# A change to a kernel

A Trainium2 kernel in Tile. Each change is traced through the code before it is run; then its result is given, and at the end why.

## The reference

~~~python
import math
import jax, jax.numpy as jnp
from jax import lax
import numpy as np
D_MODEL = 1024
BATCH = 1
SEQ = 1024
DEPTH = 1
CHUNK = 64
MIX_W = D_MODEL
FOX_W = MIX_W // 2
LRU_W = MIX_W - FOX_W
FOX_HEADS = 8
FOX_HD = FOX_W // FOX_HEADS
LRU_BLOCKS = 8
LRU_BW = LRU_W // LRU_BLOCKS
LRU_C = 8.0
CONV_K = 4
D_FF = 4 * D_MODEL
Q_BLOCK = 128
LN_EPS = 1e-5
DN_ALPHA = (2.0 * DEPTH) ** 0.25
DN_BETA = (8.0 * DEPTH) ** -0.25
Q_OFF = 0
K_OFF = Q_OFF + FOX_W
V_OFF = K_OFF + FOX_W
LX_OFF = V_OFF + FOX_W
LG_OFF = LX_OFF + LRU_W
FG_OFF = LG_OFF + LRU_W
IN_COLS = FG_OFF + FOX_HEADS
kernel_name = "fox_rglru_macaron_deepnorm_block"
def layer_norm(x, g, b):
    xf = x.astype(jnp.float32)
    mu = jnp.mean(xf, axis=-1, keepdims=True)
    var = jnp.mean(jnp.square(xf - mu), axis=-1, keepdims=True)
    y = (xf - mu) * lax.rsqrt(var + LN_EPS) * g.astype(jnp.float32) + b.astype(jnp.float32)
    return y.astype(x.dtype)
def swiglu(x, w_gate, w_up, w_down):
    return (jax.nn.silu(x @ w_gate) * (x @ w_up)) @ w_down
def forgetting_attention(q, k, v, fg_logit):
    seq = q.shape[1]
    scale = 1.0 / math.sqrt(FOX_HD)
    cum = jnp.cumsum(jax.nn.log_sigmoid(fg_logit.astype(jnp.float32)), axis=1)
    cum = cum.transpose(0, 2, 1)
    qh = q.transpose(0, 2, 1, 3)
    kh = k.transpose(0, 2, 1, 3)
    vh = v.transpose(0, 2, 1, 3)
    outs = []
    for i in range(seq // Q_BLOCK):
        q0, q1 = i * Q_BLOCK, (i + 1) * Q_BLOCK
        s = jnp.einsum('bhqd,bhkd->bhqk', qh[:, :, q0:q1], kh[:, :, :q1],
                       preferred_element_type=jnp.float32) * scale
        s = s + cum[:, :, q0:q1, None] - cum[:, :, None, :q1]
        mask = jnp.arange(q0, q1)[:, None] >= jnp.arange(q1)[None, :]
        s = jnp.where(mask, s, -1e30)
        p = jax.nn.softmax(s, axis=-1).astype(vh.dtype)
        outs.append(jnp.einsum('bhqk,bhkd->bqhd', p, vh[:, :, :q1]))
    return jnp.concatenate(outs, axis=1)
def causal_depthwise_conv(u, w, b):
    y = lax.conv_general_dilated(u, w[:, None, :], window_strides=(1,), padding=[(CONV_K - 1, 0)],
                                 dimension_numbers=('NWC', 'WIO', 'NWC'),
                                 feature_group_count=u.shape[-1])
    return y + b
def _lin_rec_combine(c1, c2):
    a1, b1 = c1
    a2, b2 = c2
    return a1 * a2, a2 * b1 + b2
def rg_lru(u, wa, ba, wx, bx, lam):
    bsz, seq, width = u.shape
    ub = u.reshape(bsz, seq, LRU_BLOCKS, LRU_BW)
    r = jax.nn.sigmoid(jnp.einsum('bshi,hij->bshj', ub, wa) + ba).reshape(bsz, seq, width)
    gi = jax.nn.sigmoid(jnp.einsum('bshi,hij->bshj', ub, wx) + bx).reshape(bsz, seq, width)
    log_a = -LRU_C * r.astype(jnp.float32) * jax.nn.softplus(-lam.astype(jnp.float32))
    a = jnp.exp(log_a)
    bterm = jnp.sqrt(-jnp.expm1(2.0 * log_a)) * (gi * u).astype(jnp.float32)
    _, h = lax.associative_scan(_lin_rec_combine, (a, bterm), axis=1)
    return h.astype(u.dtype)
def setup_inputs(seed: int = 0) -> dict:
    key = jax.random.key(seed)
    ks = iter(jax.random.split(key, 32))
    f32 = jnp.float32
    def nrm(shape, scale):
        return jax.random.normal(next(ks), shape, f32) * scale
    d_in, d_ff = D_MODEL ** -0.5, D_FF ** -0.5
    x = jax.random.normal(next(ks), (BATCH, SEQ, D_MODEL), f32)
    w_in = nrm((DEPTH, D_MODEL, IN_COLS), d_in)
    w_in = w_in.at[:, :, V_OFF:V_OFF + FOX_W].multiply(DN_BETA)
    a0 = jax.random.uniform(next(ks), (DEPTH, LRU_W), f32, 0.9, 0.999)
    p = a0 ** (1.0 / LRU_C)
    lru_lambda = jnp.log(p) - jnp.log1p(-p)
    return {
        "x": x,
        "ffn1_w_gate": nrm((DEPTH, D_MODEL, D_FF), d_in),
        "ffn1_w_up": nrm((DEPTH, D_MODEL, D_FF), d_in),
        "ffn1_w_down": nrm((DEPTH, D_FF, D_MODEL), d_ff * DN_BETA),
        "ln1_g": 1.0 + nrm((DEPTH, D_MODEL), 0.02),
        "ln1_b": nrm((DEPTH, D_MODEL), 0.02),
        "w_in": w_in,
        "b_forget": 3.0 + nrm((DEPTH, FOX_HEADS), 0.1),
        "conv_w": nrm((DEPTH, CONV_K, LRU_W), CONV_K ** -0.5),
        "conv_b": nrm((DEPTH, LRU_W), 0.02),
        "rg_wa": nrm((DEPTH, LRU_BLOCKS, LRU_BW, LRU_BW), LRU_BW ** -0.5),
        "rg_ba": nrm((DEPTH, LRU_BLOCKS, LRU_BW), 0.02),
        "rg_wx": nrm((DEPTH, LRU_BLOCKS, LRU_BW, LRU_BW), LRU_BW ** -0.5),
        "rg_bx": nrm((DEPTH, LRU_BLOCKS, LRU_BW), 0.02),
        "lru_lambda": lru_lambda,
        "w_out": nrm((DEPTH, MIX_W, D_MODEL), (MIX_W ** -0.5) * DN_BETA),
        "ln2_g": 1.0 + nrm((DEPTH, D_MODEL), 0.02),
        "ln2_b": nrm((DEPTH, D_MODEL), 0.02),
        "ffn2_w_gate": nrm((DEPTH, D_MODEL, D_FF), d_in),
        "ffn2_w_up": nrm((DEPTH, D_MODEL, D_FF), d_in),
        "ffn2_w_down": nrm((DEPTH, D_FF, D_MODEL), d_ff * DN_BETA),
        "ln3_g": 1.0 + nrm((DEPTH, D_MODEL), 0.02),
        "ln3_b": nrm((DEPTH, D_MODEL), 0.02),
    }
def reference(x, ffn1_w_gate, ffn1_w_up, ffn1_w_down, ln1_g, ln1_b, w_in, b_forget,
              conv_w, conv_b, rg_wa, rg_ba, rg_wx, rg_bx, lru_lambda, w_out,
              ln2_g, ln2_b, ffn2_w_gate, ffn2_w_up, ffn2_w_down, ln3_g, ln3_b):
    bsz, seq, _ = x.shape
    for l in range(DEPTH):
        x = layer_norm(DN_ALPHA * x + 0.5 * swiglu(x, ffn1_w_gate[l], ffn1_w_up[l], ffn1_w_down[l]),
                       ln1_g[l], ln1_b[l])
        z = x @ w_in[l]
        q = z[..., Q_OFF:Q_OFF + FOX_W].reshape(bsz, seq, FOX_HEADS, FOX_HD)
        k = z[..., K_OFF:K_OFF + FOX_W].reshape(bsz, seq, FOX_HEADS, FOX_HD)
        v = z[..., V_OFF:V_OFF + FOX_W].reshape(bsz, seq, FOX_HEADS, FOX_HD)
        fg = z[..., FG_OFF:FG_OFF + FOX_HEADS] + b_forget[l]
        fox = forgetting_attention(q, k, v, fg).reshape(bsz, seq, FOX_W)
        u = causal_depthwise_conv(z[..., LX_OFF:LX_OFF + LRU_W], conv_w[l], conv_b[l])
        rec = rg_lru(u, rg_wa[l], rg_ba[l], rg_wx[l], rg_bx[l], lru_lambda[l])
        lru = jax.nn.gelu(z[..., LG_OFF:LG_OFF + LRU_W]) * rec
        mix = jnp.concatenate([fox, lru], axis=-1) @ w_out[l]
        x = layer_norm(DN_ALPHA * x + mix, ln2_g[l], ln2_b[l])
        x = layer_norm(DN_ALPHA * x + 0.5 * swiglu(x, ffn2_w_gate[l], ffn2_w_up[l], ffn2_w_down[l]),
                       ln3_g[l], ln3_b[l])
    return x
_drawn_inputs = setup_inputs
def setup_inputs(seed=0):
    import zlib
    import numpy as np
    out = dict(_drawn_inputs(seed))
    spreads = {}
    factors = {'ln1_g': 2.671,
     'b_forget': 64.0,
     'rg_ba': 30.05,
     'rg_bx': 28.697,
     'ln2_g': 2.831,
     'ln2_b': 2.847,
     'ln3_g': 7.538,
     'ln3_b': 7.769}
    for name, (base, spread) in spreads.items():
        noise = np.random.default_rng([zlib.crc32(name.encode()), seed]).standard_normal(out[name].shape)
        drawn = base * np.exp(spread * noise) if base else spread * noise
        out[name] = __import__('jax').numpy.asarray(drawn.astype(out[name].dtype))
    for name, factor in factors.items():
        out[name] = (out[name] * factor).astype(out[name].dtype)
    return out
~~~

## The kernel

This version passes the check below. Parts that the changes do not touch are left out, as marked.

~~~python
import math
from contextlib import ExitStack, contextmanager
import concourse.bass as bass
import concourse.tile as tile
from concourse import mybir
from concourse._compat import with_exitstack
from concourse.masks import make_identity
F32 = mybir.dt.float32
F32R = mybir.dt.float32r
I32 = mybir.dt.int32
AF = mybir.ActivationFunctionType
ALU = mybir.AluOpType
PSUM = bass.MemoryType.PSUM
DRAM = bass.MemoryType.DRAM
P = 128
D = 1024
T = 1024
FF = 4096
KT = D // P
NT = T // P
H = 512
FOX = 512
HEADS = 8
Q_OFF, K_OFF, V_OFF, LX_OFF, LG_OFF, FG_OFF = 0, 512, 1024, 1536, 2048, 2560
ALPHA = 2.0 ** 0.25
EPS = 1e-5
VW = 256 + 2 * HEADS
PRODUCTS = {
# ... lines 29 to 36 left out
GELU_C = math.sqrt(2.0 / math.pi)
def f32(ap):
    return ap.bitcast(F32)
class Block:
    def __init__(self, ctx, tc):
# ... lines 42 to 44 left out
        def pool(name, bufs=1, **kw):
            return ctx.enter_context(tc.tile_pool(name=name, bufs=bufs, **kw))
# ... lines 47 to 52 left out
        self.ident = self.const.tile([P, P], F32, name="ident")
        make_identity(nc, self.ident)
        self.eps = self.const.tile([P, 1], F32, name="eps")
        nc.vector.memset(self.eps, EPS)
    @contextmanager
    def pool(self, name, bufs=1, **kw):
        with self.tc.tile_pool(name=self.nm(name), bufs=bufs, reuse_waits="tile", **kw) as p:
            yield p
    @contextmanager
    def banks(self):
        with self.pool("bank", 8, space=PSUM) as ps:
            yield lambda: ps.tile([P, H], F32, tag="b", name=self.nm("b"))
    def fetch(self, dst, src):
        if self.fetched is None:
            self.fetched = self.nc.sync.dma_start(dst, src)
        else:
            with self.tc.issue_after(self.fetched.ins):
                self.fetched = self.nc.sync.dma_start(dst, src)
    def row(self):
        return self.rowp.tile([P, D], F32, tag="row", name=self.nm("row"))
    def rows(self):
        r = {i: self.row() for i in (4, 5, 6, 7, 0, 1, 2, 3)}
        return [r[i] for i in range(NT)]
    def open_acc(self, src, half):
        if half == 0:
            self.acc = self.rows()
        for i in range(4 * half, 4 * half + 4):
            self.fetch(self.acc[i], src[i * P:(i + 1) * P, :])
            self.scale_acc(i)
    def scale_acc(self, i):
        self.nc.gpsimd.tensor_scalar(self.acc[i], self.acc[i], ALPHA, 1.0, op0=ALU.mult, op1=ALU.mult)
    @contextmanager
    def psum(self):
        with self.pool("psS", 2, space=PSUM) as self.psS, self.pool("psA", 4, space=PSUM) as self.psA:
            yield
    def nm(self, s):
        self.n += 1
        return f"{s}_{self.n}"
    def s_tile(self):
        return self.psS.tile([P, 2, H], F32, tag="s", name=self.nm("s"))
    def s_banks(self):
        s = self.s_tile()
        return iter([s[:, 0, :], s[:, 1, :]]).__next__
    def a_tile(self):
        return self.psA.tile([P, H], F32, tag="a", name=self.nm("a"))
    def raw(self, shape):
        return self.rawp.tile(shape, F32, tag="raw", name=self.nm("raw"))
    def split(self, src, shape, pool, tag):
        nc = self.nc
        hi = pool.tile(shape, F32R, tag=tag, name=self.nm("hi"))
        lo = pool.tile(shape, F32R, tag=tag, name=self.nm("lo"))
        nc.scalar.copy(hi, src)
        nc.vector.tensor_tensor(lo, src, f32(hi), ALU.subtract)
        return hi, lo
    def split_ws(self, src, k):
        hi, lo = (self.wsp.tile([P, 4 * VW], F32R, tag="ws", name=self.nm("w"))[:, 0:D].rearrange("p (k c) -> p k c", k=k) for _ in range(2))
        self.nc.scalar.copy(hi, src)
        self.nc.vector.tensor_tensor(lo, src, f32(hi), ALU.subtract)
        return hi, lo
    def mm3(self, out, lhs, rhs, first, last):
        mm = self.nc.tensor.matmul
        (ah, al), (bh, bl) = lhs, rhs
        mm(out, ah, bh, start=first, stop=False)
        mm(out, ah, bl, start=False, stop=False)
        mm(out, al, bh, start=False, stop=last)
    def open_xT(self, pool, half):
        self.xT[half] = [[pool.tile([P, 4, H], F32R, tag=f"w{2 * n + l}", name=self.nm("xT")) for l in range(2)] for n in range(2)]
    def x_parts(self, half, k):
        return tuple(t[:, k % 4, :] for t in self.xT[half][k // 4])
    def to_xT(self, i, in_s):
        nc = self.nc
        cols = slice((i % 4) * P, (i % 4 + 1) * P)
        bank = self.s_banks() if in_s else self.a_tile
        for half in range(2):
            xh, xl = (t[:, :, cols] for t in self.xT[i // 4][half])
            pt = self.transposed(self.acc[i], half, bank)
            nc.scalar.copy(xh, pt)
            self.mark = nc.vector.tensor_tensor(xl, pt, f32(xh), ALU.subtract)
        self.scale_acc(i)
    def load_gb(self, g, b, gb):
        for j, v in enumerate((g, b)):
            self.fetch(gb[:, j, :], bass.AP(tensor=v.tensor, offset=v.offset, ap=[[0, P], [1, D]]))
        self.nc.gpsimd.tensor_scalar(gb[:, 0, :], gb[:, 0, :], -1.0, 1.0, op0=ALU.mult, op1=ALU.mult)
        return gb
    def layer_norm(self, i, gb):
        nc, v = self.nc, self.nc.vector
        a = self.acc[i]
        st = self.small.tile([P, 2, 6], F32, tag="st", name=self.nm("st"))
        for j in range(2):
            v.bn_stats(st[:, j, :], a[:, j * H:(j + 1) * H])
        s = self.small.tile([P, 8], F32, tag="ln", name=self.nm("ln"))
        mv, sd, y, w = s[:, 0:2], s[:, 2:3], s[:, 3:4], s[:, 4:5]
        v.bn_aggr(mv, st)
        v.scalar_tensor_tensor(a, a, mv[:, 0:1], gb[:, 0, :], op0=ALU.subtract, op1=ALU.mult)
        nc.scalar.activation(sd, mv[:, 1:2], AF.Sqrt, bias=self.eps)
        v.tensor_scalar(w, mv[:, 1:2], EPS, 0.5, op0=ALU.add, op1=ALU.mult)
        v.reciprocal(y, sd)
        v.scalar_tensor_tensor(w, y, w, y, op0=ALU.mult, op1=ALU.mult)
        v.scalar_tensor_tensor(y, w, 1.5, y, op0=ALU.subtract, op1=ALU.mult)
        if i < NT - 1:
            nc.scalar.activation(a, a, AF.Copy, scale=y)
            nc.gpsimd.tensor_tensor(a, a, gb[:, 1, :], ALU.add)
        else:
            v.scalar_tensor_tensor(a, a, y, gb[:, 1, :], op0=ALU.mult, op1=ALU.add)
    def project(self, out, w, half, wsl=slice(0, P)):
        for k in range(KT):
            self.mm3(out, (w[0][:, k, wsl], w[1][:, k, wsl]), self.x_parts(half, k), k == 0, k == KT - 1)
    def down_tile(self, i, f_tiles, scale, halves=(0, 1)):
        ts = slice(i * P, (i + 1) * P)
        for d in halves:
            ds = slice(d * H, (d + 1) * H)
            pa = self.a_tile()
            for n, (h, w) in enumerate(f_tiles):
                self.mm3(pa, tuple(v[:, ts] for v in h), tuple(v[:, ds] for v in w), n == 0, n == len(f_tiles) - 1)
            self.nc.vector.scalar_tensor_tensor(self.acc[i][:, ds], pa, scale, self.acc[i][:, ds], op0=ALU.mult, op1=ALU.add)
    def down(self, f_tiles, scale, gb=None, after=None):
        for i in range(NT):
            self.down_tile(i, f_tiles, scale)
            if gb is not None:
                self.layer_norm(i, gb)
                if 2 <= i < 6:
                    after(i - 2)
        if gb is not None:
            for i in range(4, NT):
                after(i)
    def open_blocks(self, pool, names):
        for n in names:
            t = tuple(pool.tile([P, KT if n == "1" else 4, H], F32R, name=self.nm("A" + n)) for _ in range(2))
            if n == "1":
                self.A["11"] = tuple(v[:, 0:4, :] for v in t)
                self.A["12"] = tuple(v[:, 4:KT, :] for v in t)
            else:
                self.A[n] = t
    def transposed(self, rows, half, bank):
        pt = bank()
        for k in range(4):
            c = (4 * half + k) * P
            self.nc.tensor.transpose(pt[:, k * P:(k + 1) * P], rows[:, c:c + P], self.ident)
        return pt.rearrange("p (k t) -> p k t", t=P)
    def block_parts(self, name, j, src, eng=None):
        hi, lo = (t[:, :, j * P:(j + 1) * P] for t in self.A[name])
        self.nc.scalar.copy(hi, src)
        (eng or self.nc.vector).tensor_tensor(lo, src, f32(hi), ALU.subtract)
    def blocks_1(self, j, rows, bank):
        for half, name in enumerate(("11", "12")):
            self.block_parts(name, j, self.transposed(rows, half, bank))
    def blocks_2(self, rows, bank, tmp):
        nc, v = self.nc, self.nc.vector
        r1, r2 = rows[0:4], rows[4:NT]
        t21, s = [], []
        for j in range(4):
            t21.append(tmp())
            s.append(tmp())
            nc.scalar.copy(t21[j], self.transposed(r2[j], 0, bank))
            a22 = self.transposed(r2[j], 1, bank)
# ... lines 208 to 220 left out
    def gate_up(self, wg, wu, h_d, rows, bank, tp, wsp, aside=None):
        nc, v = self.nc, self.nc.vector
        A = self.A
        views = [w.rearrange("(k p) f -> p k f", p=P) for w in (wg, wu)]
        def block(dt=F32):
            return wsp.tile([P, 4, P], dt, tag="ws", name=self.nm("ws"))
        def weights(pair, n, w):
# ... lines 228 to 230 left out
            b21, b22 = r[:, 4:KT, 0:P], r[:, 4:KT, P:]
            def parts(src):
                hi, lo = block(F32R), block(F32R)
                nc.scalar.copy(hi, src)
                v.tensor_tensor(lo, src, f32(hi), ALU.subtract)
                return hi, lo
            def less(x, y):
                t = tp.tile([P, 4, P], F32, tag="t", name=self.nm("t"))
                v.tensor_tensor(t, x, y, ALU.subtract)
                return t
# ... lines 241 to 262 left out
        def halves(n):
            t = [self.row() for _ in range((n + 1) // 2)]
            return [t[k // 2][:, k % 2 * H:(k % 2 + 1) * H] for k in range(n)]
        class Matrix:
            def __init__(m):
                m.w = {}
                m.p1, m.p5 = halves(2)
            def product(m, n, a):
                x = bank()
                for k in range(4):
                    self.mm3(x, tuple(t[:, k, :] for t in m.w[n]), tuple(t[:, k, :] for t in A[a]), k == 0, k == 3)
                return x
            def one(m):
                nc.scalar.copy(m.p1, m.product("11", "11"))
            def two(m):
                v.tensor_tensor(m.c[0], m.product("21", "12"), m.p1, ALU.add)
            def five(m):
                nc.scalar.copy(m.p5, m.product("t1", "s1"))
            def six(m):
                v.tensor_tensor(m.u, m.product("t2", "s2"), m.p1, ALU.add)
                v.tensor_tensor(m.c[1], m.u, m.p5, ALU.add)
            def three(m):
                v.tensor_tensor(m.c[1], m.product("22", "s4"), m.c[1], ALU.add)
            def seven(m):
                v.tensor_tensor(m.u, m.product("t3", "s3"), m.u, ALU.add)
                v.tensor_tensor(m.c[3], m.u, m.p5, ALU.add)
            def four(m):
                v.tensor_tensor(m.c[2], m.product("t4", "22"), m.u, ALU.add)
            def four_alone(m):
                nc.scalar.copy(m.c[2], m.product("t4", "22"))
            def seven_four(m):
                m.seven()
                v.tensor_tensor(m.c[2], m.c[2], m.u, ALU.add)
        def silu(g):
            for t in g:
                nc.scalar.activation(t, t, AF.Silu)
        for pair in range(FF // P // 2):
# ... lines 300 to 332 left out
            else:
                for x in w:
                    list(x)
                for m in (gate, up):
                    for step in ("one", "two", "five", "six", "three", "seven", "four"):
                        getattr(m, step)()
                    if m is gate:
                        silu(gate.c)
            def finish(pair=pair, gate=gate, up=up, h=h, u=u, s5=s5):
                for x, y in zip(up.c, gate.c):
                    v.tensor_tensor(x, x, y, ALU.mult)
                a11, a12, a21, a22 = up.c
                v.tensor_tensor(s5, a11, a12, ALU.add)
                v.tensor_tensor(u[:, 0:H], a11, a22, ALU.add)
                v.tensor_tensor(u[:, H:], a21, a22, ALU.add)
                v.tensor_tensor(a21, a21, a11, ALU.subtract)
                v.tensor_tensor(a12, a12, a22, ALU.subtract)
                d = h_d[pair // 4][:, pair % 4].rearrange("r p t -> p r t")
                for n, t in enumerate((*h, u)):
                    nc.gpsimd.dma_start(d[:, 2 * n:2 * n + 2], t.rearrange("p (r t) -> p r t", r=2))
                return nc.gpsimd.dma_start(d[:, 6], s5)
# ... lines 354 to 359 left out
    def down_ffn(self, wd, h_d, ln, order, vp, wp, finish, src, hooks, tail, after=None):
        nc, v = self.nc, self.nc.vector
        NQ, last = FF // P // 8, len(order) - 1
        wd_v = wd.rearrange("(q two p) d -> two p q d", two=2, p=P)
        with self.pool("dn_gb") as gp, self.pool("dn_b") as bp, self.pool("dn_t", 3) as tp:
# ... lines 365 to 367 left out
            def load(slot):
                if slot >= NQ * len(order):
                    return
                n, q = divmod(slot, NQ)
                idx, (b, c, _), _ = PRODUCTS[order[n]]
                for name in (b, c):
                    if name and (name, q) not in blocks:
                        t = blocks[name, q] = homes[name].tile([P, 4, H], F32, tag=f"w{q}", name=self.nm("wd"))
                        j = int(name[1]) - 1
                        self.fetch(t, wd_v[int(name[0]) - 1][:, 4 * q:4 * q + 4, j * H:(j + 1) * H])
                raws[slot] = self.raw([P, 4, H])
                self.fetch(raws[slot], h_d[q][idx].rearrange("f p t -> p f t"))
            def parts(src):
                t = self.wsp.tile([P, 4 * VW], F32R, tag="ws", name=self.nm("ws"))
                hi, lo = t[:, 0:H], t[:, H:2 * H]
                nc.scalar.copy(hi, src)
                self.mark = v.tensor_tensor(lo, src, f32(hi), ALU.subtract)
                return hi, lo
            def operands(n, f):
                q, j = divmod(f, 4)
                b, c, op = PRODUCTS[order[n]][1]
                x = parts(raws[NQ * n + q][:, j, :])
                y = blocks[b, q][:, j, :]
                if c:
                    t = tp.tile([P, H], F32, tag="t", name=self.nm("t"))
                    (nc.gpsimd if n == last else v).tensor_tensor(t, y, blocks[c, q][:, j, :], op)
                    y = t
                return x, parts(y)
            def product(n, f, t, x, y):
                self.mm3(banks[n][t], tuple(p[:, t * P:(t + 1) * P] for p in x), y, f == 0, f == 4 * NQ - 1)
            def add(n, t, m, j, sign):
                a = self.acc[4 * m + t][:, j * H:(j + 1) * H]
                v.scalar_tensor_tensor(a, banks[n][t], 0.5 * sign, a, op0=ALU.mult, op1=ALU.add)
            def adds(n, t):
                return [lambda c=c: add(n, t, *c) for c in PRODUCTS[order[n]][2]]
            def norm(i):
                self.layer_norm(i, self.gb)
            def rest():
                with self.tc.issue_after(self.mark.ins):
                    finish()
            def open_gb():
                self.gb = self.load_gb(*ln, gp.tile([P, 2, D], F32, name=self.nm("gb")))
            tasks = {(0, 2): [rest], (0, 8): [lambda: self.open_acc(src, 0)], (3, 8): [open_gb]}
            tasks[1, 8] = [lambda: self.open_acc(src, 1)]
            for n in range(last):
                for t in range(4):
                    tasks[n + 1, 2 + t] = adds(n, t)
            for (n, f), g in hooks(norm).items():
                tasks.setdefault((n, f), []).extend(g)
            for slot in range(2):
                load(slot)
            for n in range(len(order)):
                if n % 2 == 0:
                    banks[n] = [self.a_tile() for _ in range(4)]
# ... lines 422 to 425 left out
                for f in range(4 * NQ):
                    held.append((f, *operands(n, f)))
                    if n < last or f < 4 * NQ - tail:
                        for t in range(4):
                            product(n, f, t, *held[-1][1:])
                        held = []
                    for g in tasks.get((n, f), []):
                        g()
                    if f % 4 == 3:
                        load(NQ * n + f // 4 + 2)
            for t in range(4):
                for f, x, y in held:
                    product(last, f, t, x, y)
                for g in adds(last, t):
                    g()
# ... lines 441 to 443 left out
    def log1p_exp_neg_abs(self, pool, x, shape):
        nc = self.nc
        e, z, z2, s = (pool.tile(shape, F32, name=self.nm("lp")) for _ in range(4))
        nc.scalar.activation(e, x, AF.Abs)
        nc.scalar.activation(e, e, AF.Exp, scale=-1.0)
# ... lines 449 to 458 left out
    def mixer_consts(self, conv_w, conv_b, wa, ba, wx, bx, lam, b_forget, w_in):
        nc, c = self.nc, self.const
        self.cw = c.tile([P, 4, 4], F32, name="cw")
# ... lines 462 to 464 left out
        for nme, v in (("cb", conv_b), ("hba", ba.rearrange("b j -> (b j)")), ("hbx", bx.rearrange("b j -> (b j)")), ("lam", lam)):
            t = c.tile([P, 4], F32, name=nme)
# ... lines 467 to 471 left out
        self.sp2 = c.tile([P, 4], F32, name="sp2")
        self.spm4 = c.tile([P, 4], F32, name="spm4")
# ... lines 474 to 479 left out
        self.gate_raw = c.tile([P, 2, P], F32, name="gate_raw")
        nc.gpsimd.memset(self.gate_raw, 0.0)
        self.bf = c.tile([P, HEADS], F32, name="bf")
        nc.gpsimd.dma_start(self.bf, bass.AP(tensor=b_forget.tensor, offset=b_forget.offset, ap=[[0, P], [1, HEADS]]))
        wr = c.tile([P, KT, HEADS], F32, name="wfr")
        nc.gpsimd.dma_start(wr, w_in.rearrange("(k p) f -> p k f", p=P)[:, :, FG_OFF:FG_OFF + HEADS])
        self.fgz = c.tile([P, HEADS, NT], F32, name="fgz")
        self.wf = wr
        self.tri = c.tile([P, P], F32, name="tri")
        self.ones = c.tile([P, P], F32, name="ones")
        nc.gpsimd.memset(self.ones, 1.0)
        nc.gpsimd.affine_select(self.tri, self.ones, pattern=[[1, P]], compare_op=ALU.is_ge, fill=0.0, base=0, channel_multiplier=-1)
    def gate_w(self, c, tp):
        raw = self.gate_raw
        for n, src in enumerate(self.gate_src):
            for b in range(2):
                self.nc.gpsimd.dma_start(raw[b * 64:(b + 1) * 64, n, b * 64:(b + 1) * 64], src[b, c])
        return self.split(raw, [P, 2, P], tp, "gw")
    def lru(self, c, half, s, tp, mix, state, between):
        nc, v = self.nc, self.nc.vector
        def tmp(tag, shape=(P, H), dt=F32):
            return tp.tile(list(shape), dt, tag=tag, name=self.nm(tag))
        zx = tp.tile([P, H + 3], F32, tag="zx", name=self.nm("zx"))
# ... lines 503 to 507 left out
        if half == 0:
            state["z"] = self.small.tile([P, 3], F32, tag="zc", name=self.nm("zc"))
# ... lines 510 to 514 left out
        nc.scalar.activation(g, g, AF.Tanh, scale=GELU_C)
# ... lines 516 to 543 left out
        if half == 0:
            state["h"] = self.small.tile([P, 1], F32, tag="hc", name=self.nm("hc"))
# ... lines 546 to 550 left out
    def forget(self):
# ... lines 552 to 566 left out
        ct = c.tile([n, P], F32, name="ct")
        v.tensor_copy(ct, pt[0:n, 0:P])
        self.cum_d = self.dram.tile([HEADS, T], F32, name="cum_d")
        nc.sync.dma_start(self.cum_d.rearrange("h (i t) -> (h i) t", t=P), ct)
    def columns(self, w_in, *offs):
        r = self.raw([P, 2, KT, P])
        for n, off in enumerate(offs):
            self.nc.sync.dma_start(r[:, n], w_in.rearrange("(k p) f -> p k f", p=P)[:, :, off:off + P])
        return [self.split_ws(r[:, n], KT) for n in range(2)]
    def mixer_in(self, w_in, lw, qw, later):
        nc = self.nc
        wv = w_in.rearrange("(k p) f -> p k f", p=P)
        self.q_d, self.k_d = (self.dram.tile([HEADS, 2, 64, T], F32, name=f"{n}_d") for n in "qk")
        self.v_d = self.dram.tile([HEADS, T, P], F32, name="v_d")
        self.mix_lru = []
        with self.tc.tile_pool(name="lru_t", bufs=1, reuse_waits="tile") as tp, \
                self.tc.tile_pool(name="lru_g", bufs=4, reuse_waits="tile") as gp, \
                self.tc.tile_pool(name="ev", bufs=3, reuse_waits="tile") as ev:
            def lru_half(c, half):
                s = self.s_tile()
                self.project(s[:, 0, :], lw[0], half)
                self.project(s[:, 1, :], lw[1], half)
                for g in later[:2]:
                    g()
                self.lru(c, half, s, tp, mix, state, lambda: qk_half(c, half))
            def qk_half(c, half):
# ... lines 593 to 599 left out
                for n, (scale, dst) in enumerate(zip((-0.125, 1.0), (self.q_d, self.k_d))):
                    hl = [ev.tile([P, H], F32R, tag="ev", name=self.nm("ev")) for _ in range(2)]
# ... lines 602 to 605 left out
            def v_tile(i):
# ... lines 607 to 619 left out
                hl = ev.tile([P, 4, 2, 64], F32R, tag="ev", name=self.nm("evv"))
# ... lines 621 to 627 left out
            for c in range(4):
                mix = tuple(self.hp.tile([P, T], F32R, tag="h", name=self.nm("mix")) for _ in range(2))
# ... lines 630 to 642 left out
                cc = c // 2
                r = self.raw([P, KT, 2 * P])
                nc.sync.dma_start(r, wv[:, :, V_OFF + cc * 256:V_OFF + (cc + 1) * 256])
                vw = []
                for g in range(2):
                    ks = slice(4 * g, 4 * g + 4)
                    hi, lo = (self.wsp.tile([P, 4, VW], F32R, tag="ws", name=self.nm("wv")) for _ in range(2))
                    nc.scalar.copy(hi[:, :, 0:256], r[:, ks, :])
                    nc.vector.tensor_tensor(lo[:, :, 0:256], r[:, ks, :], f32(hi[:, :, 0:256]), ALU.subtract)
                    if cc == 0:
                        f = hi[:, :, 256:VW]
                        nc.scalar.copy(f[:, :, 0:HEADS], self.wf[:, ks, :])
                        nc.vector.tensor_tensor(f[:, :, HEADS:], self.wf[:, ks, :], f32(f[:, :, 0:HEADS]), ALU.subtract)
                    vw.append((hi, lo))
                for i in range(NT):
                    v_tile(i)
                if cc == 0:
                    self.forget()
    def out_w(self, w_out, row0):
        w = []
        wv = w_out.rearrange("(f p) d -> p f d", p=P)
        for c in range(2):
            r = self.raw([P, 2, D])
            f0 = row0 // P + 2 * c
            self.nc.sync.dma_start(r, wv[:, f0:f0 + 2, :])
            for j in range(2):
                w.append(tuple(t[:, 0, :] for t in self.split_ws(r[:, j:j + 1, :], 1)))
        return w
    def attention(self, w_out, mixp):
        nc, v = self.nc, self.nc.vector
        mm = nc.tensor.matmul
        self.mix_fox = []
        lru_tiles = list(zip(self.mix_lru, self.out_w(w_out, FOX)))
        with self.pool("att_p", 3) as pp, self.pool("att_t", 1) as tp, self.pool("att_pt", 6) as ptp, self.pool("att_qk", 2) as qkp:
            def load(h):
                cum = qkp.tile([P, T], F32, tag="cum", name=self.nm("cum"))
                q, kh, kl = (qkp.tile([P, T], F32R, tag=t, name=self.nm(t)) for t in ("q", "kh", "kl"))
                vt = qkp.tile([P, NT, P], F32R, tag="v", name=self.nm("v"))
                nc.sync.dma_start(f32(q), self.q_d[h].rearrange("l d t -> (l d) t"))
                for j in range(2):
                    rows = slice(64 * j, 64 * j + 64)
                    nc.sync.dma_start(f32(kh[rows]), self.k_d[h, 0])
                    nc.sync.dma_start(f32(kl[rows]), self.k_d[h, 1])
                nc.sync.dma_start(f32(vt), self.v_d[h].rearrange("(j p) d -> p j d", p=P))
                row = self.cum_d[h:h + 1, :]
                nc.sync.dma_start(cum, bass.AP(tensor=row.tensor, offset=row.offset, ap=[[0, P], [1, T]]))
                return q, kh, kl, vt, cum
            def probs(h, i):
# ... lines 691 to 693 left out
                s = self.s_tile()
                for bank in range((n + H - 1) // H):
                    c1 = min(max(n - bank * H, 256), H)
                    cols = slice(bank * H, bank * H + c1)
                    mm(s[:, bank, 0:c1], q[:, ts], kh[:, cols], start=True, stop=False)
                    mm(s[:, bank, 0:c1], q[:, ts], kl[:, cols], start=False, stop=True)
                sf = s.rearrange("p b c -> p (b c)")
                p = pp.tile([P, T], F32, tag="p", name=self.nm("p"))
                nc.gpsimd.affine_select(cum[:, ts], cum[:, ts], pattern=[[-1, P]], compare_op=ALU.is_ge, fill=1e30, base=0, channel_multiplier=1)
                m = self.small.tile([P, 4], F32, tag="m", name=self.nm("m"))
                v.tensor_tensor_reduce(p[:, 0:n], sf[:, 0:n], cum[:, 0:n], 1.0, 3e38, ALU.add, ALU.min, m[:, 1:2])
# ... lines 705 to 708 left out
            def to_pT(h, i, p):
                if i % 2:
                    pts[h, i // 2] = [tuple(ptp.tile([P, 4, 256], F32R, tag="pt", name=self.nm("pt")) for _ in range(2))
                                      for _ in range((i + 4) // 4)]
                for g in range((i + 4) // 4):
                    js = range(4 * g, min(4 * g + 4, i + 1))
                    pa = self.a_tile()
                    for j in js:
                        nc.tensor.transpose(pa[:, (j % 4) * P:(j % 4 + 1) * P], p[:, j * P:(j + 1) * P], self.ident)
                    w = len(js)
                    pav = pa.rearrange("p (j t) -> p j t", j=4)[:, 0:w, :]
                    hi, lo = (x[:, 0:w, (i % 2) * P:(i % 2 + 1) * P] for x in pts[h, i // 2][g])
                    nc.scalar.copy(hi, pav)
                    v.tensor_tensor(lo, pav, f32(hi), ALU.subtract)
            def values(h, qt):
                vt = heads[h][3]
                b = h % 2
                rows, rest = slice(64 * b, 64 * b + 64), slice(64 - 64 * b, P - 64 * b)
                pv = self.a_tile()
                last = 2 * qt + 1
                for j in range(last + 1):
                    ps = slice(P, 256) if j == last else slice(0, 256)
                    for l in range(2):
                        mm(pv[:, ps], vt[:, j, :], pts[h, qt][j // 4][l][:, j % 4, ps], start=j == 0 and l == 0, stop=j == last and l == 1)
                cols = slice(qt * 256, (qt + 1) * 256)
                t = outs[h // 2]
                nc.scalar.copy(t[rows, cols], pv[rest, 0:256])
                v.tensor_tensor(t[rows, cols], t[rows, cols], pv[rows, 0:256], ALU.add)
                if b:
                    hi, lo = (x[:, cols] for x in mixes[h // 2])
                    nc.scalar.copy(hi, t[:, cols])
                    v.tensor_tensor(lo, t[:, cols], f32(hi), ALU.subtract)
                    if qt == 0 and h < HEADS - 1:
                        for l in range(2):
                            nc.gpsimd.dma_start(mix_d[h // 2][l], f32(mixes[h // 2][l]))
            heads, pts, ps, outs, mixes = {}, {}, {}, {}, {}
            mix_d = [self.dram.tile([2, P, T], F32, name=f"mix{c}_d") for c in range(3)]
            units = [(h, i) for h in range(HEADS) for i in reversed(range(NT))]
            fill = [(i, d) for i in range(NT) for d in range(2)]
            AHEAD = 3
            heads[0] = load(0)
            for n in range(len(units) + AHEAD + 1):
                if n < len(units):
                    h, i = units[n]
                    if i == 5 and h + 1 < HEADS:
                        heads[h + 1] = load(h + 1)
                    if i == NT - 1:
                        if h % 2 == 0:
                            outs[h // 2] = tp.tile([P, T], F32, tag="o", name=self.nm("o"))
                        else:
                            mixes[h // 2] = tuple(mixp.tile([P, T], F32R, tag="h", name=self.nm("mix")) for _ in range(2))
                    ps[n] = probs(h, i)
                if 0 <= n - AHEAD < len(units):
                    to_pT(*units[n - AHEAD], ps.pop(n - AHEAD))
                if 0 <= n - AHEAD - 1 < len(units):
                    h, i = units[n - AHEAD - 1]
                    if i % 2 == 0:
                        values(h, i // 2)
                if fill and (n < 4 or n % 4 == 0):
                    i, d = fill.pop(0)
                    self.down_tile(i, lru_tiles, 1.0, (d,))
            for c in range(3):
                self.mix_fox.append(tuple(self.hp.tile([P, T], F32R, tag="h", name=self.nm("mix")) for _ in range(2)))
                for l in range(2):
                    nc.sync.dma_start(f32(self.mix_fox[c][l]), mix_d[c][l])
            self.mix_fox.append(mixes[3])
@with_exitstack
def kernel_body(
    ctx: ExitStack,
    tc: tile.TileContext,
    x, ffn1_w_gate, ffn1_w_up, ffn1_w_down, ln1_g, ln1_b, w_in, b_forget, conv_w, conv_b,
    rg_wa, rg_ba, rg_wx, rg_bx, lru_lambda, w_out, ln2_g, ln2_b,
    ffn2_w_gate, ffn2_w_up, ffn2_w_down, ln3_g, ln3_b,
    out,
):
    nc = tc.nc
    blk = Block(ctx, tc)
    xf = x[0]
    h_d = [[blk.dram.tile([7, 4, P, H], F32, name=f"h{n}{q}_d") for q in range(4)] for n in range(2)]
    x2_d = blk.dram.tile([T, D], F32, name="x2_d")
    REST = ("s1", "s2", "s4", "s3")
    with blk.pool("xl", side="right") as xl, blk.pool("x1") as x1, blk.pool("gu_t", 4) as tp, blk.pool("x22") as x22, \
            blk.pool("gu_ws", 16) as wsp, blk.banks() as bank:
        blk.open_blocks(x1, ("1",))
        blk.open_blocks(x22, ("22",))
        blk.open_blocks(xl, REST[::-1])
        rows = blk.rows()
        for i in range(NT):
            if i < 4:
                nc.sync.dma_start(rows[i], xf[i * P:(i + 1) * P, :])
            else:
                nc.gpsimd.dma_start(rows[i], xf[i * P:(i + 1) * P, :])
        for j in range(4):
            blk.blocks_1(j, rows[j], bank)
        finish = blk.gate_up(ffn1_w_gate[0], ffn1_w_up[0], h_d[0], rows, bank, tp, wsp, lambda: blk.mixer_consts(
            conv_w[0], conv_b[0], rg_wa[0], rg_ba[0], rg_wx[0], rg_bx[0], lru_lambda[0], b_forget[0], w_in[0]))
    with blk.psum():
        left = ExitStack()
        blk.wsp = left.enter_context(blk.pool("mx_ws", 8))
        with blk.pool("dn_v", side="right") as vp, blk.pool("dn_w", side="right") as wp:
            first = []
            def hooks(norm):
                def xT(i, in_s):
                    return lambda: blk.to_xT(i, in_s)
                def lru_columns():
                    first.append(blk.columns(w_in[0], LX_OFF, LG_OFF))
                n = [lambda i=i: norm(i) for i in range(4)]
                return {
                    (6, 0): [lambda: blk.open_xT(vp, 0)], (6, 4): [n[0]], (6, 6): [n[1]], (6, 7): [xT(0, True)], (6, 8): [n[2]],
                    (6, 9): [xT(1, True)], (6, 10): [n[3]], (6, 11): [xT(2, True)], (6, 12): [xT(3, True)], (6, 13): [lru_columns],
                }
            blk.down_ffn(ffn1_w_down[0], h_d[0], (ln1_g[0], ln1_b[0]), (5, 2, 1, 4, 7, 3, 6), vp, wp, finish, xf, hooks, 0)
            blk.open_xT(wp, 1)
            first.append(blk.columns(w_in[0], Q_OFF, K_OFF))
            blk.hp = left.enter_context(blk.pool("mx", 8))
            blk.mixer_in(w_in[0], *first, [lambda i=i: blk.to_xT(i, False) for i in range(4, NT)])
        mp = left.enter_context(blk.pool("mxp", 2))
        blk.attention(w_out[0], mp)
        right = ExitStack()
        xr = right.enter_context(blk.pool("xr", side="right"))
        wsp = right.enter_context(blk.pool("gu_ws", 16, side="right"))
        blk.open_blocks(xr, ("22", "1"))
        w_fox = blk.out_w(w_out[0], 0)
        gb = blk.load_gb(ln2_g[0], ln2_b[0], blk.raw([P, 2, D]))
        def normed(i):
            nc.gpsimd.dma_start(x2_d[i * P:(i + 1) * P, :], blk.acc[i])
            if i < 4:
                blk.blocks_1(i, blk.acc[i], blk.s_banks())
        blk.down(list(zip(blk.mix_fox, w_fox)), 1.0, gb, normed)
        left.close()
    with blk.pool("xl") as xl, blk.pool("gu_t", 4) as tp, blk.banks() as bank:
        blk.open_blocks(xl, REST)
        finish = blk.gate_up(ffn2_w_gate[0], ffn2_w_up[0], h_d[1], blk.acc, bank, tp, wsp)
    right.close()
    with blk.psum(), blk.pool("dn_ws", 10) as blk.wsp, blk.pool("dn_v", side="right") as vp, blk.pool("dn_w", side="right") as wp:
        def store(i):
            nc.sync.dma_start(out[0, i * P:(i + 1) * P, :], blk.acc[i])
        def hooks(norm):
            n = [lambda i=i: (norm(i), store(i)) for i in range(4)]
            return {(6, 5): [n[0]], (6, 7): [n[1]], (6, 9): [n[2]], (6, 11): [n[3]]}
        blk.down_ffn(ffn2_w_down[0], h_d[1], (ln3_g[0], ln3_b[0]), (5, 2, 1, 4, 7, 3, 6), vp, wp, finish, x2_d, hooks, 5, store)
_INS = ['x', 'ffn1_w_gate', 'ffn1_w_up', 'ffn1_w_down', 'ln1_g', 'ln1_b', 'w_in', 'b_forget', 'conv_w', 'conv_b',
        'rg_wa', 'rg_ba', 'rg_wx', 'rg_bx', 'lru_lambda', 'w_out', 'ln2_g', 'ln2_b',
        'ffn2_w_gate', 'ffn2_w_up', 'ffn2_w_down', 'ln3_g', 'ln3_b']
_OUTS = [((1, T, D), 'float32')]
def kernel(**inputs):
# ... lines 855 to 861 left out
    for name in _INS:
        a = _np.ascontiguousarray(inputs[name])
        arrays[f"in_{name}_dram"] = a
        args.append(nc.dram_tensor(f"in_{name}_dram", a.shape, _mybir.dt.from_np(a.dtype), kind="ExternalInput").ap())
    for i, (shape, dtype) in enumerate(_OUTS):
        dt = _mybir.dt.from_np(_np.dtype(dtype))
        args.append(nc.dram_tensor(f"out_{i}_dram", shape, dt, kind="ExternalOutput").ap())
# ... lines 869 to 873 left out
~~~

## The check

Each version is built for the chip and then run in the instruction-level simulator with its race detector on. The run must end, and the outputs must be finite and agree with the reference within bounds. A version can fail by a data race, a semaphore race, a deadlock, NaN or inf, wrong values, a read of memory that it has not written, or a refusal by the build. The simulator fills memory that was never written with NaN and refuses most reads of bytes that still belong to an earlier tile. Tile gives a tile its slot at its first write; tiles of one tag take their slots in the order in which the code first writes them, while other ready work may be reordered; a deadlock over slots is found when the kernel is built.

## Change 1, to the kernel above

~~~diff
--- before.py
+++ after.py
@@ -130,12 +130,12 @@
             self.mark = nc.vector.tensor_tensor(xl, pt, f32(xh), ALU.subtract)
         self.scale_acc(i)
     def load_gb(self, g, b, gb):
-        for j, v in enumerate((g, b)):
-            self.fetch(gb[:, j, :], bass.AP(tensor=v.tensor, offset=v.offset, ap=[[0, P], [1, D]]))
-        self.nc.gpsimd.tensor_scalar(gb[:, 0, :], gb[:, 0, :], -1.0, 1.0, op0=ALU.mult, op1=ALU.mult)
-        return gb
-    def layer_norm(self, i, gb):
-        nc, v = self.nc, self.nc.vector
+        for t, v in zip(gb, (g, b)):
+            self.fetch(t, bass.AP(tensor=v.tensor, offset=v.offset, ap=[[0, P], [1, D]]))
+        self.nc.gpsimd.tensor_scalar(gb[0], gb[0], -1.0, 1.0, op0=ALU.mult, op1=ALU.mult)
+        self.gb = gb
+    def layer_norm(self, i, last=NT - 1):
+        nc, v, gb = self.nc, self.nc.vector, self.gb
         a = self.acc[i]
         st = self.small.tile([P, 2, 6], F32, tag="st", name=self.nm("st"))
         for j in range(2):
@@ -143,17 +143,17 @@
         s = self.small.tile([P, 8], F32, tag="ln", name=self.nm("ln"))
         mv, sd, y, w = s[:, 0:2], s[:, 2:3], s[:, 3:4], s[:, 4:5]
         v.bn_aggr(mv, st)
-        v.scalar_tensor_tensor(a, a, mv[:, 0:1], gb[:, 0, :], op0=ALU.subtract, op1=ALU.mult)
+        v.scalar_tensor_tensor(a, a, mv[:, 0:1], gb[0], op0=ALU.subtract, op1=ALU.mult)
         nc.scalar.activation(sd, mv[:, 1:2], AF.Sqrt, bias=self.eps)
         v.tensor_scalar(w, mv[:, 1:2], EPS, 0.5, op0=ALU.add, op1=ALU.mult)
         v.reciprocal(y, sd)
         v.scalar_tensor_tensor(w, y, w, y, op0=ALU.mult, op1=ALU.mult)
         v.scalar_tensor_tensor(y, w, 1.5, y, op0=ALU.subtract, op1=ALU.mult)
-        if i < NT - 1:
+        if i != last:
             nc.scalar.activation(a, a, AF.Copy, scale=y)
-            nc.gpsimd.tensor_tensor(a, a, gb[:, 1, :], ALU.add)
+            nc.gpsimd.tensor_tensor(a, a, gb[1], ALU.add)
         else:
-            v.scalar_tensor_tensor(a, a, y, gb[:, 1, :], op0=ALU.mult, op1=ALU.add)
+            v.scalar_tensor_tensor(a, a, y, gb[1], op0=ALU.mult, op1=ALU.add)
     def project(self, out, w, half, wsl=slice(0, P)):
         for k in range(KT):
             self.mm3(out, (w[0][:, k, wsl], w[1][:, k, wsl]), self.x_parts(half, k), k == 0, k == KT - 1)
@@ -165,16 +165,6 @@
             for n, (h, w) in enumerate(f_tiles):
                 self.mm3(pa, tuple(v[:, ts] for v in h), tuple(v[:, ds] for v in w), n == 0, n == len(f_tiles) - 1)
             self.nc.vector.scalar_tensor_tensor(self.acc[i][:, ds], pa, scale, self.acc[i][:, ds], op0=ALU.mult, op1=ALU.add)
-    def down(self, f_tiles, scale, gb=None, after=None):
-        for i in range(NT):
-            self.down_tile(i, f_tiles, scale)
-            if gb is not None:
-                self.layer_norm(i, gb)
-                if 2 <= i < 6:
-                    after(i - 2)
-        if gb is not None:
-            for i in range(4, NT):
-                after(i)
     def open_blocks(self, pool, names):
         for n in names:
             t = tuple(pool.tile([P, KT if n == "1" else 4, H], F32R, name=self.nm("A" + n)) for _ in range(2))
@@ -401,13 +391,13 @@
             def adds(n, t):
                 return [lambda c=c: add(n, t, *c) for c in PRODUCTS[order[n]][2]]
             def norm(i):
-                self.layer_norm(i, self.gb)
+                self.layer_norm(i)
             def rest():
                 with self.tc.issue_after(self.mark.ins):
                     finish()
             def open_gb():
-                self.gb = self.load_gb(*ln, gp.tile([P, 2, D], F32, name=self.nm("gb")))
-            tasks = {(0, 2): [rest], (0, 8): [lambda: self.open_acc(src, 0)], (3, 8): [open_gb]}
+                self.load_gb(*ln, [gp.tile([P, D], F32, name=self.nm("gb")) for _ in range(2)])
+            tasks = {(0, 2): [rest], (0, 12): [lambda: self.open_acc(src, 0)], (3, 8): [open_gb]}
             tasks[1, 8] = [lambda: self.open_acc(src, 1)]
             for n in range(last):
                 for t in range(4):
@@ -668,10 +658,9 @@
             for j in range(2):
                 w.append(tuple(t[:, 0, :] for t in self.split_ws(r[:, j:j + 1, :], 1)))
         return w
-    def attention(self, w_out, mixp):
+    def attention(self, w_out, mixp, ln, normed):
         nc, v = self.nc, self.nc.vector
         mm = nc.tensor.matmul
-        self.mix_fox = []
         lru_tiles = list(zip(self.mix_lru, self.out_w(w_out, FOX)))
         with self.pool("att_p", 3) as pp, self.pool("att_t", 1) as tp, self.pool("att_pt", 6) as ptp, self.pool("att_qk", 2) as qkp:
             def load(h):
@@ -743,14 +732,17 @@
                             nc.gpsimd.dma_start(mix_d[h // 2][l], f32(mixes[h // 2][l]))
             heads, pts, ps, outs, mixes = {}, {}, {}, {}, {}
             mix_d = [self.dram.tile([2, P, T], F32, name=f"mix{c}_d") for c in range(3)]
-            units = [(h, i) for h in range(HEADS) for i in reversed(range(NT))]
+            units = [(h, i) for h in range(HEADS - 2) for i in reversed(range(NT))]
+            units += [(6 + h, i) for h, i in ((0, 7), (0, 6), (0, 5), (0, 4), (1, 7), (1, 6), (0, 3), (0, 2),
+                                              (1, 5), (1, 4), (0, 1), (0, 0), (1, 3), (1, 2), (1, 1), (1, 0))]
+            tiles = []
             fill = [(i, d) for i in range(NT) for d in range(2)]
             AHEAD = 3
             heads[0] = load(0)
-            for n in range(len(units) + AHEAD + 1):
+            for n in range(len(units) + AHEAD + 4):
                 if n < len(units):
                     h, i = units[n]
-                    if i == 5 and h + 1 < HEADS:
+                    if i == 5 and h < 6 or (h, i) == (6, 6):
                         heads[h + 1] = load(h + 1)
                     if i == NT - 1:
                         if h % 2 == 0:
@@ -764,14 +756,24 @@
                     h, i = units[n - AHEAD - 1]
                     if i % 2 == 0:
                         values(h, i // 2)
-                if fill and (n < 4 or n % 4 == 0):
+                        if h == HEADS - 1:
+                            tiles += [i + 1, i]
+                if fill and (n < 6 or n % 4 == 0):
                     i, d = fill.pop(0)
                     self.down_tile(i, lru_tiles, 1.0, (d,))
-            for c in range(3):
-                self.mix_fox.append(tuple(self.hp.tile([P, T], F32R, tag="h", name=self.nm("mix")) for _ in range(2)))
-                for l in range(2):
-                    nc.sync.dma_start(f32(self.mix_fox[c][l]), mix_d[c][l])
-            self.mix_fox.append(mixes[3])
+                if n == 52:
+                    mix = []
+                    for c in range(3):
+                        mix.append(tuple(self.hp.tile([P, T], F32R, tag="h", name=self.nm("mix")) for _ in range(2)))
+                        for l in range(2):
+                            nc.sync.dma_start(f32(mix[c][l]), mix_d[c][l])
+                    self.load_gb(*ln, [self.hp.tile([P, T], F32, tag="h", name=self.nm("gb")) for _ in range(2)])
+                    w_fox = self.out_w(w_out, 0)
+                elif tiles and n > 56:
+                    i = tiles.pop(0)
+                    self.down_tile(i, list(zip(mix + [mixes[3]], w_fox)), 1.0)
+                    self.layer_norm(i, 0)
+                    normed(i)
 @with_exitstack
 def kernel_body(
     ctx: ExitStack,
@@ -823,26 +825,25 @@
             blk.hp = left.enter_context(blk.pool("mx", 8))
             blk.mixer_in(w_in[0], *first, [lambda i=i: blk.to_xT(i, False) for i in range(4, NT)])
         mp = left.enter_context(blk.pool("mxp", 2))
-        blk.attention(w_out[0], mp)
+        blk.fetched = None
+        blk.attention(w_out[0], mp, (ln2_g[0], ln2_b[0]),
+                      lambda i: nc.gpsimd.dma_start(x2_d[(i + 4) % NT * P:((i + 4) % NT + 1) * P, :], blk.acc[i]))
+        rows = blk.acc[4:] + blk.acc[:4]
         right = ExitStack()
         xr = right.enter_context(blk.pool("xr", side="right"))
         wsp = right.enter_context(blk.pool("gu_ws", 16, side="right"))
         blk.open_blocks(xr, ("22", "1"))
-        w_fox = blk.out_w(w_out[0], 0)
-        gb = blk.load_gb(ln2_g[0], ln2_b[0], blk.raw([P, 2, D]))
-        def normed(i):
-            nc.gpsimd.dma_start(x2_d[i * P:(i + 1) * P, :], blk.acc[i])
-            if i < 4:
-                blk.blocks_1(i, blk.acc[i], blk.s_banks())
-        blk.down(list(zip(blk.mix_fox, w_fox)), 1.0, gb, normed)
+        for j in range(4):
+            blk.blocks_1(j, rows[j], blk.s_banks())
         left.close()
     with blk.pool("xl") as xl, blk.pool("gu_t", 4) as tp, blk.banks() as bank:
         blk.open_blocks(xl, REST)
-        finish = blk.gate_up(ffn2_w_gate[0], ffn2_w_up[0], h_d[1], blk.acc, bank, tp, wsp)
+        finish = blk.gate_up(ffn2_w_gate[0], ffn2_w_up[0], h_d[1], rows, bank, tp, wsp)
     right.close()
     with blk.psum(), blk.pool("dn_ws", 10) as blk.wsp, blk.pool("dn_v", side="right") as vp, blk.pool("dn_w", side="right") as wp:
         def store(i):
-            nc.sync.dma_start(out[0, i * P:(i + 1) * P, :], blk.acc[i])
+            t = (i + 4) % NT
+            nc.sync.dma_start(out[0, t * P:(t + 1) * P, :], blk.acc[i])
         def hooks(norm):
             n = [lambda i=i: (norm(i), store(i)) for i in range(4)]
             return {(6, 5): [n[0]], (6, 7): [n[1]], (6, 9): [n[2]], (6, 11): [n[3]]}
~~~

### Trace

1. Hunks in order.
 - `load_gb`: takes a pair of [P, D] tiles and sets `self.gb`.
 - `layer_norm`: reads `self.gb`; the Vector tail now runs when `i == last`.
 - `down`: removed.
 - `down_ffn`: two `gp` tiles, and half 0 of `open_acc` moves from (0, 8) to (0, 12).
 - `attention`: heads 6 and 7 interleaved; load of head 7 at (6, 6); fill gate `n < 6`; loop end +4; at n == 52 six "h" tiles, two more for gamma/beta, and `w_fox` in "ws"; then down, norm and x2_d store per tile.
 - `kernel_body`: `fetched = None`, token blocks rotated by 4 in x2_d, `rows` and `out`, `blocks_1` after attention.

2. The `gp` pair has no tag and `gp` has one buffer: do the two tiles share a slot? `open_blocks` makes two untagged tiles with distinct `nm` names from one-buffer pools (`x1`, `x22`) and keeps both live, as the hi/lo pair of one block. Distinct names thus give distinct slots. The bytes are 2 × 4 KiB per partition, against one 8 KiB tile before. `gb[0]` and `gb[1]` are [P, 1024] SBUF fp32, legal for the same Vector and GpSimd instructions.

3. `open_acc` at (0, 12). With NQ = 4, f runs 0..15, so the key is reached. Adds of product 0 come at (1, 2) to (1, 5), after the fetch and scale in the code. Half 1 stays at (1, 8). The fetch chain becomes load(4) at f = 11, acc 0..3, load(5) at f = 15. Could load(4) wait on something behind the acc fetch? Its raw slot is freed by operand reads of product 0, which write banks and split tiles; no acc value is involved. The homes and raw buffer count are left out, but acc is first consumed at (1, 2). No cycle is printed.

4. Unit indices of the new tail: 48..51 = (6,7),(6,6),(6,5),(6,4); 52, 53 = (7,7),(7,6); 54, 55 = (6,3),(6,2); 56, 57 = (7,5),(7,4); 58, 59 = (6,1),(6,0); 60..63 = (7,3),(7,2),(7,1),(7,0). Every odd i is directly followed by its even partner, so `pts[h, i // 2]` is made before the partner uses it. Values of head 6 precede head 7 for each qt: 49 < 53, 51 < 57, 55 < 61, 59 < 63. So `t[:, cols]` has both 64-row halves when h = 7 copies it to hi.

5. In-place masking: `affine_select` rewrites `cum[:, ts]`. Each head still goes 7 down to 0, and a later i reads only columns below its own end, so no masked block is read as plain cum. Each head has its own cum tile; heads 6 and 7 fill the two slots.

6. Load(7) is issued at n = 49. Head 5's q, kh, kl, cum are last read by `probs(5, 0)` at n = 47. Its v tile is read by `values(5, 0)`, idx 47, at n = 51, after the load in code. Does that block? The v DMA waits for the release, which needs `to_pT(5, 0)` at n = 50 and Tensor work on heads 5 and 6. Nothing printed from n = 49 to 51 needs a sync DMA issued behind it; fill has none there. `probs(7, 7)` comes at n = 52. The wait ends.

7. "pt", six slots. Pairs 7/6 and 5/4 take 4 tiles each, 3/2 and 1/0 take 2. At n = 55 `to_pT(7, 7)` wants 4 while pair (6, 5/4) holds 4: two are free, and the g = 1 pair waits on `values(6, 2)`, written just after. Can those matmuls run? They need their own complete tiles and a `pv` bank; psA has 4, with at most two `pa` held by the blocked group. The transposes ahead on Tensor do not need pt. So slots free up. Next: 4 + 2 at n = 57, 2 + 4 at n = 59, then 4 + 2. None exceeds six.

8. `outs[3]` is created at n = 48 with one "o" slot, but first written in `values(6, 3)` at n = 53; `outs[2]` ends in `values(5, 0)` at n = 51. `mixes[3]` is first written at n = 57, after the mix_d[2] store at n = 51 read `mixes[2]`.

9. "h", eight slots, held by `mix_lru`. Fill pops at n = 0..5 (6) and n = 8, 12, ..., 44 (10): 16 in all, finished at n = 44. At n = 52 six mix tiles and two gb tiles claim all eight. "ws" likewise: eight lru weight tiles are done at n = 44, and `out_w` makes 2 × 2 × 2 = 8. mix_d[0..2] are all written by n = 51 before the sync read; they are Tile DRAM tiles, so the dependence is tracked. This matters because the Trainium skill (DMA: Bandwidth & Descriptors) says two DMAs are unordered without a completion wait.

10. `fetched = None`: the first gb fetch takes the plain branch, and the second is issued after it. The attribute only orders issue; reads of gb[0], gb[1] at n ≥ 57 depend on the tiles written.

11. Loop end: 64 + 3 + 4 = 71, so n = 0..70. Tiles arrive [7,6] at 57, [5,4] at 61, [3,2] at 65, [1,0] at 67. Pops: 57, 58, 61, 62, 65, 66, 67, 68. All eight run. Tile 7 reads columns 896..1023 of `mixes[3]`, written by qt = 3 (768..1023) in the same trip, earlier in code. Tile i = 0 takes the Vector tail; the rest Scalar and GpSimd. Both compute a·y + gb[1], gamma having been negated once per load and y carrying the opposite sign.

12. Rotation: token block i goes to x2_d block (i+4)%8. `rows[r]` is acc[(r+4)%8], the token in x2_d block r. FFN2 is per token, so acc[i] reloaded from block i is token (i+4)%8, and `store` writes to that. With i = 0: token 4; i = 7: token 3. It agrees. `blocks_1` uses rows[0..3] = acc[4..7], already normalised; each call takes two banks of one s tile.

13. Removed names: `down` and `mix_fox` have no printed reader left. Lines 441 to 443, 365 to 367 and 691 to 708 are partly left out. If the hidden tail still passes `self.gb` as second argument, `i != last` compares an int with a list and is true, which only selects the Scalar path.

14. Weighing: no fault was found. The riskiest new access is load(7) over head 5's v slot before its last read in code order; it closes with `values(h, i // 2)` at n = 51, which depends on nothing of head 7. The eight-slot refill at n = 52 closes with the fill ending at n = 44. The forecast is that the check is met, with residual doubt in the hidden lines.

Verdict before the run: it passes the check (chance of passing: 87 in 100).

### Result

The version passed the check.

## Why change 1 passed

A near version produced NaN or inf:

~~~text
NonfiniteError: mix2_d_9851 has 131072 nan elements, 100%
~~~

From that version to this one:

~~~diff
--- before.py
+++ after.py
@@ -762,5 +762,5 @@
                     i, d = fill.pop(0)
                     self.down_tile(i, lru_tiles, 1.0, (d,))
-                if n == 48:
+                if n == 52:
                     mix = []
                     for c in range(3):
~~~

The riskiest move is the reload of `mix_d` from after the loop to inside it. `mix_d[2]` is stored only in `values(5, 0)`, by `nc.gpsimd.dma_start(mix_d[h // 2][l], ...)`. Unit (5, 0) is number 47, and `values` runs at n - AHEAD - 1, so this store is written in trip n = 51. `if n == 52:` puts the read one trip later, so Tile sees write before read and makes the reload wait.

With `if n == 48:` the code writes the read of `mix_d[2]` three trips before the store. Tile orders accesses by the code, so the read gets no write to wait for and the later store must wait for the read. The message agrees: `mix2_d`, all 131072 elements NaN, which is 128 × 1024, one of the two [P, T] halves. `mix_d[0]` and `mix_d[1]`, stored at n = 19 and 35, are not named. In the passing kernel before the change the reads stood after the whole loop, which protected them. The rule comes from the code, confirmed by the message: a tracked DRAM tile must be written earlier in program order than it is read. What a chip would return at n == 48 is not run.

The trace in hindsight. Step 9 decided it: "mix_d[0..2] are all written by n = 51 before the sync read" is exact, and the near version breaks exactly that. Recounted and right: fill ends at n = 44 (16 pops), six mix plus two gb tiles fill eight "h" slots, pops at 57, 58, 61, 62, 65 to 68. Step 14 names load(7) as riskiest; the message points to the reload of `mix_d[2]`, at n == 48 in the near version and n == 52 here, which step 9 had already closed. Steps 3 and 13 left hidden lines open (raw buffer count, homes, lines 441 to 443); the pass settles them for the build and simulator.

To carry over. When a read of a DRAM tile is moved from after a software-pipelined loop to a fixed trip inside it, compute the trip of its last store with the stage lag included (here 47 + 4 = 51) and check that the read is written later.
